# A change to a kernel

A Trainium2 kernel in raw Bass. Each change is traced through the code before it is run; then its result is given, and at the end why.

## The inputs

From the reference program:

~~~python
D_MODEL = 1024
BATCH = 1
SEQ = 2048
DEPTH = 1
CHUNK = 64
HEAD_DIM = 64
EPS = 1e-6
A_HEADS = 8
A_KV_HEADS = 2
A_GROUP = A_HEADS // A_KV_HEADS
WINDOW = 128
WINDOW_CHUNKS = WINDOW // CHUNK
B_HEADS = 8
Q_RANK = 256
KV_RANK = 128
IDX_HEADS = 4
IDX_DIM = 64
TOPK_MAX = 256
B_QBLOCK = 128
D_MIX = A_HEADS * HEAD_DIM + B_HEADS * HEAD_DIM
D_FF = -(-8 * D_MODEL // (3 * 256)) * 256
IN_SIZES = (A_HEADS * HEAD_DIM,
            A_KV_HEADS * HEAD_DIM,
            A_KV_HEADS * HEAD_DIM,
            Q_RANK,
            KV_RANK,
            IDX_DIM,
            IDX_HEADS)
D_IN = sum(IN_SIZES)
kernel_name = "hymba_swa_sink_dsa_alibi_sandwich_adaln"
_drawn_inputs = setup_inputs
def setup_inputs(seed: int = 0) -> dict:
    key = jax.random.key(seed)
    ks = jax.random.split(key, 20)
    f32 = jnp.float32
    def nrm(k, shape, scale):
        return jax.random.normal(k, shape, f32) * scale
    def gain(k, n):
        return 1.0 + 0.05 * jax.random.normal(k, (DEPTH, n), f32)
    return {
        "x": jax.random.normal(ks[0], (BATCH, SEQ, D_MODEL), f32),
        "c": jax.random.normal(ks[1], (BATCH, D_MODEL), f32),
        "w_ada": nrm(ks[2], (DEPTH, D_MODEL, 6 * D_MODEL), 0.5 * D_MODEL ** -0.5),
        "b_ada": nrm(ks[3], (DEPTH, 6 * D_MODEL), 0.01),
        "g_pre_mix": gain(ks[4], D_MODEL),
        "g_post_mix": gain(ks[5], D_MODEL),
        "w_in": nrm(ks[6], (DEPTH, D_MODEL, D_IN), D_MODEL ** -0.5),
        "q_norm_g": gain(ks[7], Q_RANK),
        "kv_norm_g": gain(ks[8], KV_RANK),
        "w_uq": nrm(ks[9], (DEPTH, Q_RANK, B_HEADS * HEAD_DIM), Q_RANK ** -0.5),
        "w_qidx": nrm(ks[10], (DEPTH, Q_RANK, IDX_HEADS * IDX_DIM), Q_RANK ** -0.5),
        "w_ukv": nrm(ks[11], (DEPTH, KV_RANK, 2 * HEAD_DIM), KV_RANK ** -0.5),
        "a_sinks": nrm(ks[12], (DEPTH, A_HEADS), 0.5),
        "w_o": nrm(ks[13], (DEPTH, D_MIX, D_MODEL), D_MIX ** -0.5),
        "g_pre_ffn": gain(ks[14], D_MODEL),
        "g_post_ffn": gain(ks[15], D_MODEL),
        "w_gate_up": nrm(ks[16], (DEPTH, D_MODEL, 2 * D_FF), D_MODEL ** -0.5),
        "w_down": nrm(ks[17], (DEPTH, D_FF, D_MODEL), D_FF ** -0.5),
    }
def setup_inputs(seed=0):
    import zlib
    import numpy as np
    out = dict(_drawn_inputs(seed))
    spreads = {}
    factors = {'g_post_mix': 3.341,
     'kv_norm_g': 4.01,
     'a_sinks': 8.0,
     'g_pre_ffn': 3.076,
     'g_post_ffn': 3.94}
    for name, (base, spread) in spreads.items():
        noise = np.random.default_rng([zlib.crc32(name.encode()), seed]).standard_normal(out[name].shape)
        drawn = base * np.exp(spread * noise) if base else spread * noise
        out[name] = __import__('jax').numpy.asarray(drawn.astype(out[name].dtype))
    for name, factor in factors.items():
        out[name] = (out[name] * factor).astype(out[name].dtype)
    return out
~~~

## The kernel

This version passes the check below. Parts that the changes do not touch are left out, as marked.

~~~python
from contextlib import ExitStack
import concourse.bass as bass
from concourse import mybir
F32 = mybir.dt.float32
F32R = mybir.dt.float32r
BF16 = mybir.dt.bfloat16
F16 = mybir.dt.float16
I32 = mybir.dt.int32
ALU = mybir.AluOpType
ACT = mybir.ActivationFunctionType
AX = mybir.AxisListType
P = 128
D = 1024
T = 2048
KD = D // P
CHUNK = 64
HD = 64
HEADS = 8
A_KV = 2
Q_RANK = 256
# ... lines 21 to 26 left out
NB = T // P
EPS = 1e-6
SCALE = HD ** -0.5
IDX_SCALE = IDX_HEADS ** -0.5 * HD ** -0.5
# ... lines 31 to 33 left out
BANK = 512
SLOPES = [2.0 ** (-8.0 * (h + 1) / HEADS) for h in range(HEADS)]
# ... lines 36 to 38 left out
def modulation(nc, w):
    with ExitStack() as ctx:
        def sb(name, shape, dt=F32):
            return ctx.enter_context(nc.sbuf_tensor(name, shape, dt))
        def sem(name):
            return ctx.enter_context(nc.semaphore(name))
        NCH = 6 * D // BANK
# ... lines 46 to 51 left out
        wada = sb("wada", [P, 2, KD, BANK])
# ... lines 53 to 56 left out
        ps = ctx.enter_context(nc.psum_tensor("mod_ps", [P, 2, BANK], F32))
# ... lines 58 to 68 left out
        def _(sp):
# ... lines 70 to 75 left out
            for n in range(NCH):
                if n >= 2:
                    sp.wait_ge(prod, n - 1)
                sp.dma_start(wada[:, n % 2], wa[:, :, n * BANK:(n + 1) * BANK]).then_inc(wada_in[n % 2], 16)
# ... lines 80 to 83 left out
        def _(act):
            act.wait_ge(small_in, 96)
            nc.scalar.activation(cth[:], ccol[:], ACT.Tanh, scale=0.5).then_inc(c_tanh, 1)
        @block.vector
        def _(dve):
            nc.vector.memset(ones[:], 1.0).then_inc(c_steps, 1)
            dve.wait_ge(small_in, 96)
            nc.vector.tensor_scalar(chalf[:], ccol[:], 0.5, None, ALU.mult).then_inc(c_steps, 1)
            dve.wait_ge(c_steps, 2)
            dve.wait_ge(c_tanh, 1)
            nc.vector.scalar_tensor_tensor(cact[:], cth[:], 1.0, chalf[:], ALU.add, ALU.mult).then_inc(c_steps, 1)
            dve.wait_ge(c_steps, 3)
            for k in range(KD):
                nc.vector.tensor_scalar(cwide[:, k, :], ones[:], cact[:, k:k + 1], None, ALU.mult).then_inc(wide, 1)
            for n in range(NCH):
                dve.wait_ge(prod, n + 1)
                nc.vector.tensor_tensor(mod[:, n * BANK:(n + 1) * BANK], ps[:, n % 2, :],
                                        brow[:, n * BANK:(n + 1) * BANK], ALU.add).then_inc(summed, 1)
            dve.wait_ge(summed, NCH)
            for half in range(2):
                sh, sc, gt = (mod[:, (3 * half + i) * D:(3 * half + i + 1) * D] for i in range(3))
                nc.vector.scalar_tensor_tensor(out[:, 3 * half, :], sc, 1.0, gains[:, 2 * half, :],
                                               ALU.add, ALU.mult).then_inc(scaled, 1)
                nc.vector.tensor_copy(out[:, 3 * half + 1, :], sh).then_inc(scaled, 1)
                nc.vector.tensor_tensor(out[:, 3 * half + 2, :], gt, gains[:, 2 * half + 1, :],
                                        ALU.mult).then_inc(scaled, 1)
        @block.tensor
        def _(pe):
            pe.wait_ge(wide, KD)
            for n in range(NCH):
# ... lines 114 to 116 left out
                for k in range(KD):
                    mm = nc.tensor.matmul(ps[:, n % 2, :], cwide[:, k, :], wada[:, n % 2, k, :],
                                          start=(k == 0), stop=(k == KD - 1))
                mm.then_inc(prod, 1)
# ... lines 121 to 126 left out
def mixing_steps():
    steps = ([("norm", 0), ("transposes", 0)] + [("proj", 0, c) for c in range(5)]
             + [("queries", "A", 0), ("gains", 0), ("latent", 0), ("latent_up", 0), ("norm", 1)])
# ... lines 130 to 136 left out
    for h in range(HEADS):
        steps.append(("head", "A", 0, h, None, range(0)))
        front_a(1, h)
    steps += [("queries", "A", 1), ("gains", 1), ("latent", 1), ("latent_up", 1), ("norm", 2)]
    for b in range(NB):
        nxt = b + 1 if b + 1 < NB else None
# ... lines 143 to 146 left out
        if not nxt:
            steps.append(("queries", "B", b))
        for h in range(HEADS if nxt else 0):
            steps.append(("head", "A", nxt, h, chosen, range(done, done + BESIDE_A[h])))
            done += BESIDE_A[h]
            if b + 2 < NB:
                front_a(b + 2, h)
            if h == 3:
                add(("queries", "B", b))
        for h in range(HEADS):
            steps.append(("head", "B", b, h, chosen, range(done, done + BESIDE_B[h])))
            done += BESIDE_B[h]
            if b + 2 < NB:
                add(*{0: [("queries", "A", b + 2), ("gains", b + 2)], 2: [("latent", b + 2)],
                      4: [("latent_up", b + 2)]}.get(h, []))
            if b + 3 < NB and h == 6:
# ... lines 163 to 166 left out
WORK_USES = {"transposes": lambda s: 2, "proj": lambda s: (s[2] + 1) % 2, "latent": lambda s: 2,
             "latent_up": lambda s: 1, "queries": lambda s: 1,
             "scores": lambda s: IDX_HEADS * len(key_chunks("B", s[1]))}
SPLITS = {"latent": 2, "latent_up": 3, "queries": 2}
def engine_order(engine):
    steps, beside = mixing_steps()
    out, late = [], []
    for s in steps:
        lag = LAG[engine].get(s[0], 0)
        if s in beside:
# ... lines 177 to 180 left out
            continue
# ... lines 182 to 189 left out
def key_tiles(kind, b):
    if kind == "B":
        return list(range(b + 1))
    return [b - 1, b] if b else [0]
def key_chunks(kind, b):
    cols = P * len(key_tiles(kind, b))
    return [(o, min(BANK, cols - o)) for o in range(0, cols, BANK)]
class Plan:
    def __init__(self):
        self.steps = mixing_steps()[0]
        self.heads = [s[1:4] for s in self.steps if s[0] == "head"]
        self.head_no = {h: i for i, h in enumerate(self.heads)}
        self.chunk0, self.group0 = [], []
        m = t = 0
        for kind, b, h in self.heads:
            self.chunk0.append(m)
            self.group0.append(t)
            m += len(key_chunks(kind, b))
            t += -(-len(key_tiles(kind, b)) // 4)
        self.chunk0.append(m)
        self.group0.append(t)
        self.work0, self.score0, self.split0 = {}, {}, {}
        u = r = v = 0
        for s in self.steps:
# ... lines 214 to 216 left out
            if s[0] == "scores":
                self.score0[s[1]] = r
                r += IDX_HEADS * len(key_chunks("B", s[1]))
# ... lines 220 to 222 left out
    def last_piece(self, kind, b):
        return self.chunk0[self.head_no[kind, b, HEADS - 1] + 1]
    def groups(self, i):
        tiles = key_tiles(*self.heads[i][0:2])
        return [tiles[j:j + 4] for j in range(0, len(tiles), 4)]
def mixing(nc, w):
    plan = Plan()
    with ExitStack() as ctx:
        def sb(name, shape, dt=F32):
            return ctx.enter_context(nc.sbuf_tensor(name, shape, dt))
        def psum(name, shape):
            return ctx.enter_context(nc.psum_tensor(name, shape, F32))
        def sem(name):
            return ctx.enter_context(nc.semaphore(name))
        w_in = sb("w_in", [P, KD, D_IN])
        w_uq = sb("w_uq", [P, Q_RANK // P, HEADS * HD])
        w_qi = sb("w_qi", [P, Q_RANK // P, IDX_HEADS * HD])
        w_uk2 = sb("w_uk2", [P, 2 * HD])
        w_uv = sb("w_uv", [P, HD])
# ... lines 242 to 244 left out
        sink = sb("sink", [P, HEADS])
        ident = sb("ident", [P, P])
        slope_id = sb("slope_id", [P, HEADS, P], F32R)
# ... lines 248 to 256 left out
        vb = sb("vb", [P, NB, HD])
        q_hi = {"A": sb("qa_hi", [P, HEADS, P], F32R), "B": sb("qb_hi", [P, HEADS, P], F32R)}
        q_lo = {"A": sb("qa_lo", [P, HEADS, P], F32R), "B": sb("qb_lo", [P, HEADS, P], F32R)}
# ... lines 260 to 266 left out
        kk = sb("kk", [P, 3, 2, HD])
# ... lines 268 to 272 left out
        relu = sb("relu", [P, 2, BANK])
# ... lines 274 to 277 left out
        powers = sb("powers", [P, 17])
        digit = sb("digit", [P, 17])
        cand = sb("cand", [P, 1], I32)
        above_it = sb("above_it", [P, 1], I32)
        unit = sb("unit", [P, 1])
        reject = sb("reject", [P, 1], I32)
        count = sb("count", [P, 1])
        need = sb("need", [P, 1])
        logit = sb("logit", [P, 2, T + 4])
        prob = sb("prob", [P, 2, T + 4])
# ... lines 288 to 302 stand in the diff
        x_loaded = sem("x_loaded")
        x_ssq = sem("x_ssq")
        x_rstd = sem("x_rstd")
        h_scaled = sem("h_scaled")
        h_ready = sem("h_ready")
        work_full = sem("work_full")
        work_free = sem("work_free")
        key_twice = sem("key_twice")
        raw_ready = sem("raw_ready")
        split_done = sem("split_done")
        lat_ssq = sem("lat_ssq")
        lat_rstd = sem("lat_rstd")
        lat_ready = sem("lat_ready")
        relu_used = sem("relu_used")
        piece_full = sem("piece_full")
# ... lines 318 to 331 stand in the diff
        block = ctx.enter_context(nc.Block())
        N_W = 11
        def bias_of(kind, b, o, n):
            if kind == "A":
                return bias_a[:, (P if b == 0 else 0) + o:][:, 0:n]
            if b < 2:
                return bias_v[:, 2 * P - P * (b + 1) + o:][:, 0:n]
            return bias_b[:, o:o + n]
        @block.sync
        def _(sp):
# ... lines 342 to 348 left out
            for i in range(2):
                sp.dma_start(w_uk2[:, i * HD:(i + 1) * HD], w["w_ukv"][:, 0:HD]).then_inc(weights_in, 16)
            sp.dma_start(w_uv[:], w["w_ukv"][:, HD:]).then_inc(weights_in, 16)
            sp.dma_start(gq[:], w["q_norm_g"].partition_broadcast(P)).then_inc(weights_in, 16)
            sp.dma_start(gkv[:], w["kv_norm_g"].partition_broadcast(P)).then_inc(weights_in, 16)
            sp.dma_start(sink[:], w["a_sinks"].partition_broadcast(P)).then_inc(weights_in, 16)
            def load_x(b):
                sp.wait_ge(work_full, plan.work0["transposes", b - 1] + 2)
                sp.dma_start(x_in[:], w["x"][b * P:(b + 1) * P, :]).then_inc(x_loaded, 16)
            for b in (1, 2):
                load_x(b)
            for i, (kind, b) in enumerate(OUT_ORDER):
                if kind == "A" and 1 <= b and b + 2 < NB:
                    load_x(b + 2)
                sp.wait_ge(o_copied, i + 1)
# ... lines 364 to 372 stand in the diff
            def link(ins):
                step[0] += 1
                ins.then_inc(pool_step, 1)
                pool.wait_ge(pool_step, step[0])
            link(nc.gpsimd.memset(ident[:], 0.0))
            nc.gpsimd.affine_select(out=ident[:], in_=ident[:], compare_op=ALU.not_equal, fill=1.0, base=0,
                                    pattern=[[-1, P]], channel_multiplier=1).then_inc(dist_made, 1)
            nc.gpsimd.iota(score[:], [[-1, T]], base=T - P, channel_multiplier=1,
                           allow_small_or_imprecise_dtypes=True).then_inc(dist_made, 1)
            link(nc.gpsimd.memset(neg_half[:], -0.5))
            pool.wait_ge(weights_in, 16 * N_W)
            for s in plan.steps:
                if s[0] not in ("norm", "gains"):
                    continue
# ... lines 387 to 392 left out
                for j, width in jobs:
                    link(nc.gpsimd.tensor_scalar(rstd[:, j:j + 1], ssq[:, j:j + 1], 1.0 / width, EPS,
                                                 ALU.mult, ALU.add))
                for j, width in jobs:
                    ins = nc.gpsimd.tensor_tensor(rstd[:, j:j + 1], rstd[:, j:j + 1], neg_half[:], ALU.pow)
                    if j == jobs[-1][0]:
                        ins.then_inc(out_ready, 1)
                    else:
                        link(ins)
# ... lines 402 to 405 left out
        def _(pe):
# ... lines 407 to 410 left out
            def transposes(s):
# ... lines 412 to 414 left out
                for half in range(2):
                    ps = next_work(u)
                    for j in range(4):
                        k = 4 * half + j
                        mm = nc.tensor.transpose(ps[:, j * P:(j + 1) * P], x_in[:, k * P:(k + 1) * P], ident[:])
                    mm.then_inc(work_full, 1)
                    u += 1
            def proj(s):
# ... lines 423 to 428 left out
                n0, n1 = c * BANK, min((c + 1) * BANK, D_IN)
                for k in range(KD) if c == 2 else range(4 * (part % 2), 4 * (part % 2) + 4):
                    mm = nc.tensor.matmul(ps[:, 0:n1 - n0], h_T[:, k, :], w_in[:, k, n0:n1],
                                          start=(k == 0), stop=(k == KD - 1))
                if part != 0 and part != 2:
                    mm.then_inc(work_full, 1)
            def latent(s):
# ... lines 436 to 439 left out
                for j in range(3):
                    nc.tensor.transpose(ps[:, j * P:(j + 1) * P], kk[:, j, :, :].rearrange("p a d -> p (a d)"),
                                        ident[:])
                pe.wait_ge(lat_ready, 2 * (b + 1))
                mm = nc.tensor.transpose(ps[:, 3 * P:4 * P], lat[:, Q_RANK:], ident[:])
                mm.then_inc(work_full, 1)
                ps = next_work(u + 1)
                for j in range(2):
                    mm = nc.tensor.transpose(ps[:, j * P:(j + 1) * P], lat[:, j * P:(j + 1) * P], ident[:])
                mm.then_inc(work_full, 1)
            def latent_up(s):
# ... lines 451 to 459 left out
                mm = nc.tensor.matmul(ps[:, 3 * P:3 * P + HD], latT[:, b % 2, 2, :], w_uv[:], start=True, stop=True)
                mm.then_inc(work_full, 1)
            def queries(s):
# ... lines 463 to 465 left out
                for n in range(4):
                    if kind == "A":
                        pe.wait_ge(work_free, plan.work0["proj", b, 0] + 1)
                        mm = nc.tensor.transpose(ps[:, n * P:(n + 1) * P], pj[:, n * P:(n + 1) * P], ident[:])
                        continue
                    for k in range(2):
                        mm = nc.tensor.matmul(ps[:, n * P:(n + 1) * P], w_uq[:, k, n * P:(n + 1) * P],
                                              latT[:, b % 2, k, :], start=(k == 0), stop=(k == 1))
                mm.then_inc(work_full, 1)
            def scores(s):
# ... lines 476 to 478 left out
                for o, n in key_chunks("B", b):
# ... lines 480 to 485 left out
            def piece(i, c):
                kind, b, h = plan.heads[i]
                g = h // (HEADS // A_KV)
                if c == 0 and h == 0:
                    last = ("latent_up", b) if kind == "A" else ("queries", "B", b)
                    pe.wait_ge(split_done, plan.split0[last] + SPLITS[last[0]])
                    if kind == "B" and b >= 2:
                        pe.wait_ge(bias_ready, b - 1)
                o, n = key_chunks(kind, b)[c]
# ... lines 495 to 498 left out
                if kind == "B":
                    spans = [(0, n, kb[:, o:o + n])]
                else:
                    spans = [(j * P, P, ka[:, g, t % 4, :]) for j, t in enumerate(key_tiles(kind, b))]
                for at, width, keys in spans:
                    out = ps[:, at:at + width]
                    nc.tensor.matmul(out, q_hi[kind][:, h, :], keys, start=True, stop=False)
                    nc.tensor.matmul(out, q_lo[kind][:, h, :], keys, start=False, stop=False)
                    mm = nc.tensor.matmul(out, slope_id[:, h, :], bias_of(kind, b, o, n)[:, at:at + width],
                                          start=False, stop=True)
                mm.then_inc(piece_full, 1)
            def transpose_group(i, g):
# ... lines 511 to 517 stand in the diff
                    c = (4 * g + j) * P
                    mm = nc.tensor.transpose(tbank[t % 2][:, j * P:(j + 1) * P], prob[:, i % 2, c:c + P], ident[:])
                mm.then_inc(pt_full, 1)
            def weighted_values(i, g):
                kind, b, h = plan.heads[i]
# ... lines 523 to 549 stand in the diff
            i = 0
            for s in plan.steps:
                if s[0] == "transposes":
                    transposes(s)
                elif s[0] == "proj":
                    proj(s)
                elif s[0] == "latent":
                    latent(s)
                elif s[0] == "latent_up":
                    latent_up(s)
                elif s[0] == "queries":
                    queries(s)
                elif s[0] == "scores":
                    scores(s)
# ... lines 564 to 570 stand in the diff
            def copy_out(out, src, scale=1.0):
                nc.scalar.activation(out, src, ACT.Copy, scale=scale).then_inc(work_free, 1)
            def pairs(ap):
                return ap.rearrange("p (j t) -> p j t", t=P)
            def norm(s):
                b = s[1]
                act.wait_ge(x_loaded, 16 * (b + 1))
                if b:
                    act.wait_ge(lat_rstd, b)
                    act.wait_ge(work_full, plan.work0["proj", b - 1, 4] + 1)
                nc.scalar.activation(squares, x_in[:], ACT.Square, accum_out=ssq[:, 0:1]).then_inc(x_ssq, 1)
            def transposes(s):
                u = plan.work0[s]
                for half in range(2):
                    act.wait_ge(work_full, u + half + 1)
                    copy_out(h_T[:, 4 * half:4 * half + 4, :], pairs(work[(u + half) % 2][:]))
            def proj(s):
# ... lines 588 to 592 left out
                if c == 0:
                    if b:
                        act.wait_ge(lat_ready, 2 * b)
                        act.wait_ge(work_full, plan.work0["queries", "A", b - 1] + 1)
                act.wait_ge(work_full, u + 1)
                n0, n1 = c * BANK, min((c + 1) * BANK, D_IN)
# ... lines 599 to 602 left out
                nc.scalar.activation(squares[:, 0:Q_RANK], pj[:, C_CQ:C_CQ + Q_RANK], ACT.Square,
                                     accum_out=ssq[:, 1:2]).then_inc(act_step, 1)
                act.wait_ge(act_step, b + 1)
                nc.scalar.activation(squares[:, 0:KV_RANK], pj[:, C_CKV:C_CKV + KV_RANK], ACT.Square,
                                     accum_out=ssq[:, 2:3]).then_inc(lat_ssq, 1)
                nc.scalar.activation(kk[:, 0:2, :, :],
                                     pj[:, C_KA:C_KA + P].rearrange("p (g d) -> p g d", g=2).unsqueeze(2)
                                     .to_broadcast([P, 2, 2, HD]), ACT.Copy).then_inc(key_twice, 1)
                nc.scalar.activation(kk[:, 2, :, :], pj[:, C_KI:C_KI + HD].unsqueeze(1).to_broadcast([P, 2, HD]),
                                     ACT.Copy).then_inc(key_twice, 1)
            def latent(s):
# ... lines 614 to 616 left out
                if b >= 4:
                    act.wait_ge(pv_done, plan.group0[plan.head_no["A", b - 3, HEADS - 1] + 1])
                nc.scalar.activation(va[:, b % 4, :], pj[:, C_VA:C_VA + P], ACT.Copy)
                if ("scores", b - 2) in plan.work0:
                    act.wait_ge(relu_used, plan.score0[b - 2] + IDX_HEADS * len(key_chunks("B", b - 2)))
                nc.scalar.activation(widx[:, b % 2, :], pj[:, C_WI:C_WI + IDX_HEADS], ACT.Copy, scale=IDX_SCALE)
# ... lines 623 to 627 left out
                nc.scalar.activation(ka[0:HD, :, b % 4, :], pairs(keys[0:HD, 0:2 * P]), ACT.Copy)
                nc.scalar.activation(ki[0:HD, b * P:(b + 1) * P], keys[0:HD, 2 * P:], ACT.Copy)
                nc.scalar.activation(k_hi[HD:P, 0:3, :], pairs(keys[HD:P, :]), ACT.Copy)
                nc.scalar.activation(raw[HD:P, 0:3, :], pairs(keys[HD:P, :]), ACT.Copy).then_inc(raw_ready, 1)
                copy_out(latT[:, b % 2, 2, :], ps[:, 3 * P:4 * P])
                act.wait_ge(work_full, u + 2)
                copy_out(latT[:, b % 2, 0:2, :], pairs(work[(u + 1) % 2][:, 0:2 * P]))
            def latent_up(s):
# ... lines 636 to 640 left out
                nc.scalar.activation(kb[0:HD, b * P:(b + 1) * P], ps[0:HD, 2 * P:3 * P], ACT.Copy)
                nc.scalar.activation(k_hi[HD:P, 0, :], ps[HD:P, 2 * P:3 * P], ACT.Copy)
                nc.scalar.activation(raw[HD:P, 2, :], ps[HD:P, 2 * P:3 * P], ACT.Copy)
                high_twice(qi_hi, pairs(ps[:, 0:2 * P]), 1.0)
                nc.scalar.activation(raw[:, 0:2, :], pairs(ps[:, 0:2 * P]), ACT.Copy).then_inc(raw_ready, 1)
                copy_out(vb[:, b, :], ps[:, 3 * P:3 * P + HD])
            def high_twice(dst, src, scale):
                for r in range(2):
                    for half in range(2):
                        nc.scalar.activation(dst[half * HD:(half + 1) * HD, r::2, :], src[r * HD:(r + 1) * HD],
                                             ACT.Copy, scale=scale)
            def queries(s):
# ... lines 653 to 658 left out
                src = pairs(work[u % 2][:])
                high_twice(q_hi[kind], src, SCALE)
                copy = nc.scalar.activation(raw[:], src, ACT.Copy, scale=SCALE)
# ... lines 662 to 664 left out
            def scores(s):
# ... lines 666 to 668 left out
                for o, n in key_chunks("B", b):
                    for h in range(IDX_HEADS):
                        act.wait_ge(work_full, u + 1)
                        if r >= 2:
                            act.wait_ge(relu_used, r - 1)
                        nc.scalar.activation(relu[:, r % 2, 0:n], work[u % 2][:, 0:n], ACT.Relu).then_inc(work_free, 1)
                        u += 1
                        r += 1
            def exponent(i):
                kind, b, h = plan.heads[i]
                n = P * len(key_tiles(kind, b)) + (kind == "A")
# ... lines 680 to 696 stand in the diff
                    if t >= 2:
                        act.wait_ge(pv_done, t - 1)
                    nc.scalar.activation(probT[:, t % 2, 0:n], tbank[t % 2][:, 0:n], ACT.Copy).then_inc(pt_ready, 1)
            def copy_output(i):
                kind, b, h = plan.heads[i]
# ... lines 702 to 721 stand in the diff
                if s[0] == "norm":
                    norm(s)
                elif s[0] == "transposes":
                    transposes(s)
                elif s[0] == "proj":
                    proj(s)
                elif s[0] == "latent":
                    latent(s)
                elif s[0] == "latent_up":
                    latent_up(s)
                elif s[0] == "queries":
                    queries(s)
                elif s[0] == "scores":
                    scores(s)
# ... lines 736 to 742 stand in the diff
            step = [0]
            def link(ins):
                step[0] += 1
                ins.then_inc(dve_step, 1)
                dve.wait_ge(dve_step, step[0])
            def norm(s):
                b = s[1]
                dve.wait_ge(x_rstd, b + 1)
                nc.vector.scalar_tensor_tensor(x_in[:], x_in[:], rstd[:, 0:1], pre[:, 0, :],
                                               ALU.mult, ALU.mult).then_inc(h_scaled, 1)
            def gains(s):
# ... lines 754 to 756 left out
                nc.vector.scalar_tensor_tensor(lat[:, 0:Q_RANK], pj[:, C_CQ:C_CQ + Q_RANK], rstd[:, 1:2], gq[:],
                                               ALU.mult, ALU.mult).then_inc(lat_ready, 1)
                nc.vector.scalar_tensor_tensor(lat[:, Q_RANK:], pj[:, C_CKV:C_CKV + KV_RANK], rstd[:, 2:3], gkv[:],
                                               ALU.mult, ALU.mult).then_inc(lat_ready, 1)
            def latent(s):
                b = s[1]
                dve.wait_ge(raw_ready, RAW_COUNT[s])
                low(ka[HD:P, :, b % 4, :], raw[HD:P, 0:2, :], k_hi[HD:P, 0:2, :])
                low(ki[HD:P, b * P:(b + 1) * P], raw[HD:P, 2, :], k_hi[HD:P, 2, :])
            def latent_up(s):
                b = s[1]
                dve.wait_ge(raw_ready, RAW_COUNT[s])
                low(kb[HD:P, b * P:(b + 1) * P], raw[HD:P, 2, :], k_hi[HD:P, 0, :])
                for r in range(2):
                    low(qi_lo[0:HD, r::2, :], raw[r * HD:(r + 1) * HD, 0:2, :], qi_hi[r * HD:(r + 1) * HD, r::2, :])
            def low(dst, whole, high):
                nc.vector.tensor_tensor(dst, whole, high.bitcast(F32), ALU.subtract).then_inc(split_done, 1)
            def queries(s):
                kind = s[1]
                dve.wait_ge(raw_ready, RAW_COUNT[s])
                for r in range(2):
                    low(q_lo[kind][0:HD, r::2, :], raw[r * HD:(r + 1) * HD],
                        q_hi[kind][r * HD:(r + 1) * HD, r::2, :])
            def scores(s):
# ... lines 781 to 783 left out
                for o, n in key_chunks("B", b):
                    for h in range(IDX_HEADS):
                        dve.wait_ge(work_free, u + 1)
                        wh = widx[:, b % 2, h:h + 1]
                        if h == 0:
                            ins = nc.vector.tensor_scalar(score[:, o:o + n], relu[:, r % 2, 0:n], wh, None, ALU.mult)
                        else:
                            ins = nc.vector.scalar_tensor_tensor(score[:, o:o + n], relu[:, r % 2, 0:n], wh,
                                                                 score[:, o:o + n], ALU.mult, ALU.add)
# ... lines 793 to 797 left out
                link(nc.vector.memset(score[0:CHUNK, L - CHUNK:L], LOWEST))
                link(nc.vector.memset(cand[:], 0))
            def reached(b, values, threshold):
                L = P * (b + 1)
                link(nc.vector.tensor_scalar(above[:, 0:L], values[:, 0:L], threshold, None,
                                             ALU.is_ge, ALU.add, accum_out=count[:]))
            def search(b, action):
# ... lines 805 to 807 left out
                if what in ("whole", "high"):
# ... lines 809 to 811 left out
                    link(nc.vector.tensor_scalar(reject[:], count[:], float(TOPK), bit, ALU.is_lt, ALU.mult))
                    link(nc.vector.scalar_tensor_tensor(cand[:], cand[:], following, reject[:],
                                                        ALU.bitwise_xor, ALU.bitwise_xor))
                elif what == "shorten":
                    link(nc.vector.tensor_copy(short[:, 0:L], score[:].bitcast(BF16)[:, 1:2 * L:2]))
                elif what == "rebase":
                    link(nc.vector.tensor_scalar(above_it[:], cand[:], 1, None, ALU.bitwise_xor))
                    link(nc.vector.tensor_tensor(unit[:], above_it[:].bitcast(F32), fcand, ALU.subtract))
                    link(nc.vector.tensor_scalar(digit[:], powers[:], unit[:], None, ALU.mult))
                    link(nc.vector.tensor_scalar(score[:, 0:L], score[:, 0:L], fcand, None, ALU.subtract))
                    link(nc.vector.tensor_copy(fcand, digit[:, 0:1]))
                elif what == "low":
                    reached(b, short, fcand)
                    following = 16 if j in (7, 15) else j + 1
                    link(nc.vector.scalar_tensor_tensor(reject[:].bitcast(F32), count[:], float(TOPK),
                                                        digit[:, j:j + 1], ALU.is_lt, ALU.mult))
                    link(nc.vector.scalar_tensor_tensor(fcand, fcand, digit[:, following:following + 1],
                                                        reject[:].bitcast(F32), ALU.add, ALU.subtract))
                elif what == "last_digits":
                    link(nc.vector.tensor_scalar(short[:, 0:L], score[:, 0:L], fcand, None, ALU.subtract))
                    link(nc.vector.tensor_copy(fcand, digit[:, 8:9]))
                else:
                    ties(b, j)
            def ties(b, part):
                L = P * (b + 1)
                thr = cand[:].bitcast(F32)
                if part == 0:
                    nc.vector.tensor_scalar(equal[:, 0:L], short[:, 0:L], thr, None, ALU.is_equal)
                    link(nc.vector.tensor_scalar(above[:, 0:L], short[:, 0:L], thr, None,
                                                 ALU.is_lt, ALU.add, accum_out=count[:]))
                    link(nc.vector.tensor_tensor_scan(rank[:, 0:L], equal[:, 0:L], equal[:, 0:L], 0.0,
                                                      ALU.add, ALU.max))
                    link(nc.vector.scalar_tensor_tensor(need[:], rank[:, L - 1:L], float(TOPK - L), count[:],
                                                        ALU.add, ALU.add))
                    return
                link(nc.vector.scalar_tensor_tensor(equal[:, 0:L], rank[:, 0:L], need[:], equal[:, 0:L],
                                                    ALU.is_gt, ALU.mult))
                link(nc.vector.tensor_tensor(above[:, 0:L], above[:, 0:L], equal[:, 0:L], ALU.add))
                if b > 2:
                    dve.wait_ge(piece_full, plan.last_piece("B", b - 1))
                nc.vector.scalar_tensor_tensor(bias_b[:, 0:L], above[:, 0:L], -BIG, ndist[:, T - L:],
                                               ALU.mult, ALU.add).then_inc(bias_ready, 1)
            def copy_piece(i, c):
                kind, b, h = plan.heads[i]
                o, n = key_chunks(kind, b)[c]
                m = plan.chunk0[i] + c
                if c == 0 and i >= 2:
                    dve.wait_ge(exp_done, i - 1)
                dve.wait_ge(piece_full, m + 1)
                nc.vector.tensor_scalar(logit[:, i % 2, o:o + n], lbank[m % 2][:, 0:n], 1.0, None,
                                        ALU.mult, ALU.max, accum_out=mx[:, i % 2, c:c + 1]).then_inc(piece_read, 1)
            def maximum(i):
                kind, b, h = plan.heads[i]
                cols = len(key_chunks(kind, b))
                if kind == "A":
                    L = P * len(key_tiles(kind, b))
                    nc.vector.tensor_copy(logit[:, i % 2, L:L + 1], sink[:, h:h + 1])
                    link(nc.vector.tensor_copy(mx[:, i % 2, cols:cols + 1], sink[:, h:h + 1]))
                    cols += 1
                dve.wait_ge(piece_read, plan.chunk0[i + 1])
# ... lines 872 to 880 stand in the diff
            dve.wait_ge(dist_made, 2)
            link(nc.vector.tensor_scalar(logit[:, 0, 0:T], score[:], -1.0, None, ALU.mult))
            link(nc.vector.tensor_tensor(score[:], score[:], logit[:, 0, 0:T], ALU.min))
            nc.vector.tensor_copy(ndist[:], score[:]).then_inc(consts, 1)
            link(nc.vector.tensor_copy(bias_a[:], score[:, T - 2 * P:]))
            link(nc.vector.tensor_copy(bias_v[:], score[:, T - 2 * P:]))
            nc.vector.memset(bias_a[CHUNK:P, 0:P].bitcast(F32), -BIG).then_inc(consts, 1)
            nc.vector.memset(bias_a[0:CHUNK, 0:CHUNK].bitcast(F32), -BIG).then_inc(consts, 1)
            nc.vector.memset(bias_a[0:CHUNK, 2 * P - CHUNK:].bitcast(F32), -BIG).then_inc(consts, 1)
# ... lines 890 to 892 left out
            for h in range(HEADS):
                nc.vector.tensor_scalar(slope_id[:, h, :], ident[:], SLOPES[h], None, ALU.mult).then_inc(consts, 1)
            dve.wait_ge(consts, N_CONST)
            i = 0
            for s in engine_order("vector"):
# ... lines 898 to 907 left out
                elif s[0] == "scores":
                    scores(s)
                elif s[0] == "head":
                    kind, b, h, chosen, actions = s[1:]
                    pieces = len(key_chunks(kind, b))
                    last = [] if not chosen or actions[-1] < len(SEARCH) - 1 else [actions[-1]]
                    actions = actions[0:len(actions) - len(last)] if chosen else []
                    for c in range(pieces):
                        for n in actions[c * len(actions) // pieces:(c + 1) * len(actions) // pieces]:
# ... lines 917 to 928 stand in the diff
        n += s[0] in SPLITS
        out[s] = n
    return out
RAW_COUNT = raw_counts()
OUT_ORDER = [("A", 0)] + [o for b in range(NB) for o in (("A", b + 1), ("B", b)) if o[1] < NB]
N_CONST = 25 + HEADS
def output_and_ffn(nc, w):
    NO = D // P
    HALF = KF // 2
    PANELS = NO + 2 * KF + 2 * NO
    with ExitStack() as ctx:
        def sb(name, shape, dt=F32):
            return ctx.enter_context(nc.sbuf_tensor(name, shape, dt))
        def psum(name, shape):
            return ctx.enter_context(nc.psum_tensor(name, shape, F32))
        def sem(name):
            return ctx.enter_context(nc.semaphore(name))
# ... lines 946 to 956 left out
        ident = sb("ident3", [P, P])
# ... lines 958 to 962 left out
        gbank = psum("gbank", [P, TOK])
        ubank = psum("ubank", [P, TOK])
        ybank = [psum("ybank0", [P, TOK]), psum("ybank1", [P, TOK])]
        tbank = [psum("tb0", [P, KD, P]), psum("tb1", [P, KD, P])]
# ... lines 967 to 1035 left out
        def _(pool):
            nc.gpsimd.memset(ident[:], 0.0).then_inc(pool_step, 1)
# ... lines 1038 to 1040 left out
            nc.gpsimd.affine_select(out=ident[:], in_=ident[:], compare_op=ALU.not_equal, fill=1.0, base=0,
                                    pattern=[[-1, P]], channel_multiplier=1).then_inc(consts, 1)
            with pool.Fori(0, NCHUNK * NORMS) as n:
                pool.wait_ge(sq_done, n + 1)
                nc.gpsimd.tensor_tensor(rstd[:], ssq[:], cols[:, 1:2], ALU.mult).then_inc(pool_step, 1)
# ... lines 1046 to 1050 left out
        def _(pe):
            def product(bank, slot, kt, hi, lo, k0, first, last):
                for k in range(kt):
                    rh, rl = hi[:, k0 + k, :], lo[:, k0 + k, :]
                    wh, wl = p_hi[:, slot, k, :], p_lo[:, slot, k, :]
                    nc.tensor.matmul(bank[:], wh, rh, start=(first and k == 0), stop=False)
                    nc.tensor.matmul(bank[:], wh, rl, start=False, stop=False)
                    mm = nc.tensor.matmul(bank[:], wl, rh, start=False, stop=(last and k == kt - 1))
                return mm.then_inc(panel_used, 1)
            def panel_wait(c, number):
                pe.wait_ge(panel_ready, c * PANELS + number + 1)
            def tokens_first(c, t, order):
                for k in range(KD):
                    mm = nc.tensor.transpose(tbank[t % 2][:, k, :], yT[:, k, t * P:(t + 1) * P], ident[:])
                mm.then_inc(t_full, 1)
# ... lines 1066 to 1068 left out
            with pe.Fori(0, NCHUNK) as c:
# ... lines 1070 to 1076 left out
                for t in range(TPC):
# ... lines 1078 to 1081 left out
                    for k in range(KD):
                        mm = nc.tensor.transpose(tbank[(t + 1) % 2][:, k, :], cur[:, k * P:(k + 1) * P], ident[:])
                    mm.then_inc(t_full, 1)
# ... lines 1085 to 1105 left out
        def _(act):
            def high_part(c, number, slot, kt, seen):
                act.wait_ge(raw_in[slot], 16 * seen)
                act.wait_ge(panel_used, c * PANELS + number + 1)
                nc.scalar.activation(p_hi[:, slot, 0:kt, :], raw[:, slot, 0:kt, :], ACT.Copy).then_inc(panel_high, 1)
            def empty_y(c, last_panel, out, s):
                used(act, c, last_panel)
                nc.scalar.activation(out, ybank[s][:], ACT.Copy).then_inc(y_given, 1)
            def square(src):
                nc.scalar.activation(sq_out, src, ACT.Square, accum_out=ssq[:]).then_inc(sq_done, 1)
            sq_out = th[:].bitcast(BF16)
            nc.scalar.sem_inc(y_given, 2)
            with act.Fori(0, NCHUNK) as c:
                act.wait_ge(mix_in, (c + 1) * 16)
                act.wait_ge(panel_used, c * PANELS + 2)
                nc.scalar.activation(x_hi[:], yT[:], ACT.Copy).then_inc(x_high, 1)
# ... lines 1122 to 1136 left out
                for t in range(TPC):
# ... lines 1138 to 1143 left out
                    nc.scalar.activation(x_hi[:, :, t * P:(t + 1) * P], tbank[(t + 1) % 2][:], ACT.Copy
                                         ).then_inc(x_high, 1)
                def tanh(j):
                    used(act, c, NO + 2 * j)
                    act.wait_ge(gated, 1 + c * KF + j)
                    nc.scalar.activation(th[:], gbank[:], ACT.Tanh, scale=0.5).then_inc(tanh_done, 1)
                def act_high_part(j):
                    act.wait_ge(act_made, 1 + c * KF + j + 1)
                    nc.scalar.activation(a_hi[:, bass.ds(j, 1), :].rearrange("p a n -> p (a n)"), act32[:],
                                         ACT.Copy).then_inc(act_high, 1)
# ... lines 1154 to 1181 left out
        def _(dve):
# ... lines 1183 to 1188 left out
            def scaled_rows(c, base, t, norm_no, bank, row, res_no):
# ... lines 1190 to 1192 left out
                nc.vector.scalar_tensor_tensor(cur[:], src, rstd[:], rows[:, row, :], ALU.mult, ALU.mult
# ... lines 1194 to 1203 left out
            with dve.Fori(0, NCHUNK) as c:
# ... lines 1205 to 1214 left out
                for t in range(TPC):
# ... lines 1216 to 1219 left out
                    nc.vector.scalar_tensor_tensor(cur[:], cur[:], rstd[:], rows[:, 1, :], ALU.mult, ALU.mult
# ... lines 1221 to 1227 left out
                def gate(j):
                    dve.wait_ge(tanh_done, c * KF + j + 1)
                    dve.wait_ge(act_ready, 1 + c * KF + j)
                    nc.vector.scalar_tensor_tensor(act32[:], th[:], 1.0, gbank[:], ALU.add, ALU.mult
                                                   ).then_inc(gated, 1)
                def times_up(j):
                    dve.wait_ge(gated, 1 + c * KF + j + 1)
                    used(dve, c, NO + 2 * j + 1)
                    nc.vector.scalar_tensor_tensor(act32[:], act32[:], 0.5, ubank[:], ALU.mult, ALU.mult
# ... lines 1237 to 1286 left out
~~~

## The check

Each version is built for the chip and then run in the instruction-level simulator with its race detector on. The run must end, and the outputs must be finite and agree with the reference within bounds. A version can fail by a data race, a semaphore race, a deadlock, NaN or inf, wrong values, a read of memory that it has not written, or a refusal by the build. The simulator fills memory that was never written with NaN and refuses most reads of bytes that still belong to an earlier tile. The race detector takes semaphore waits and drains, with what follows from them, as order. Queue order serves between TensorE's matmuls and transposes, except in the row-tile case below; on another engine it does not order a compute instruction's write after an earlier compute instruction's read, whatever the distance. It also counts as data races, when nothing orders them, two engines on one PSUM bank and 32-partition quadrant, reads included; two matmuls from different row tiles of one tiling mode into one bank and quadrant; and two Pool instructions in which different Q7 cores both read or both write the same 16 partitions, the cores being counted from each operand's start partition. A wait on an engine's compute instruction covers its earlier compute instructions. Most reads of SBUF or PSUM bytes last written under another tensor's name are refused, padding included.

## Change 1, to the kernel above

~~~diff
--- before.py
+++ after.py
@@ -288,15 +288,16 @@
         probT = sb("probT", [P, 2, BANK])
         mx = sb("mx", [P, 2, 5])
         negmax = sb("negmax", [P, 4])
-        total = sb("total", [P, 4])
-        rtotal = sb("rtotal", [P, 4])
-        oT = sb("oT", [P, 2, 4, P])
+        total = {"A": sb("total_a", [P, HEADS]), "B": sb("total_b", [P, HEADS])}
+        rtotal = sb("rtotal", [P, HEADS])
+        o_norm = sb("o_norm", [P, HEADS, HD])
+        oT = sb("oT", [P, 4, P])
         squares = h_T[:].rearrange("p k t -> p (k t)")
         short = rank[:].bitcast(BF16)
         work = [psum("work0", [P, BANK]), psum("work1", [P, BANK])]
         lbank = [psum("lbank0", [P, BANK]), psum("lbank1", [P, BANK])]
         tbank = [psum("tbank0", [P, BANK]), psum("tbank1", [P, BANK])]
-        obank = {"A": psum("obank_a", [P, 4, P]), "B": psum("obank_b", [P, 4, P])}
+        obank = {"A": psum("obank_a", [P, BANK]), "B": psum("obank_b", [P, BANK])}
         weights_in = sem("weights_in")
         dist_made = sem("dist_made")
         consts = sem("consts")
@@ -318,14 +319,14 @@
         piece_read = sem("piece_read")
         max_ready = sem("max_ready")
         exp_done = sem("exp_done")
-        total_inv = sem("total_inv")
-        prob_ready = sem("prob_ready")
         pt_full = sem("pt_full")
         pt_ready = sem("pt_ready")
         pv_done = sem("pv_done")
         bias_ready = sem("bias_ready")
+        o_scaled = sem("o_scaled")
+        o_turned = sem("o_turned")
         o_copied = sem("o_copied")
-        o_stored = [sem("o_stored_a"), sem("o_stored_b")]
+        o_stored = sem("o_stored")
         dve_step = sem("dve_step")
         pool_step = sem("pool_step")
         act_step = sem("act_step")
@@ -364,9 +365,8 @@
                 row0 = 0 if kind == "A" else HEADS * HD
                 sp.dma_start(
                     w["mixT"][row0:row0 + HEADS * HD, b * P:(b + 1) * P].rearrange("(j p) t -> p j t", p=P),
-                    oT[:, i % 2, :, :]).then_inc(o_stored[i % 2], 16)
-            for i in range(2):
-                sp.wait_ge(o_stored[i], 16 * NB)
+                    oT[:]).then_inc(o_stored, 16)
+            sp.wait_ge(o_stored, 16 * 2 * NB)
         @block.gpsimd
         def _(pool):
             step = [0]
@@ -511,7 +511,7 @@
                 tiles = plan.groups(i)[g]
                 t = plan.group0[i] + g
                 if g == 0:
-                    pe.wait_ge(prob_ready, i + 1)
+                    pe.wait_ge(exp_done, i + 1)
                 if t >= 2:
                     pe.wait_ge(pt_ready, t - 1)
                 for j in range(len(tiles)):
@@ -523,27 +523,38 @@
                 tiles = plan.groups(i)[g]
                 last = g == len(plan.groups(i)) - 1
                 t = plan.group0[i] + g
-                lo = HD * (h % 2)
                 pe.wait_ge(pt_ready, t + 1)
                 if g == 0 and h == 0 and b:
                     pe.wait_ge(o_copied, OUT_ORDER.index((kind, b - 1)) + 1)
                 for j, kt in enumerate(tiles):
                     v = vb[:, kt, :] if kind == "B" else va[:, kt % 4, HD * (h // 4):HD * (h // 4 + 1)]
-                    mm = nc.tensor.matmul(obank[kind][lo:lo + HD, h // 2, :], v, probT[:, t % 2, j * P:(j + 1) * P],
+                    mm = nc.tensor.matmul(obank[kind][:, h * HD:(h + 1) * HD], probT[:, t % 2, j * P:(j + 1) * P], v,
                                           start=(g == 0 and j == 0), stop=(last and j == len(tiles) - 1))
                 mm.then_inc(pv_done, 1)
+            def turn_output(i):
+                kind, b, h = plan.heads[i]
+                if h < HEADS - 1:
+                    return
+                pe.wait_ge(o_scaled, OUT_ORDER.index((kind, b)) + 1)
+                for j in range(4):
+                    mm = nc.tensor.transpose(obank[kind][:, j * P:(j + 1) * P],
+                                             o_norm[:, 2 * j:2 * j + 2, :].rearrange("p h d -> p (h d)"), ident[:])
+                mm.then_inc(o_turned, 1)
             def head(i):
-                pieces = len(key_chunks(*plan.heads[i][0:2])) if i < len(plan.heads) else 0
-                groups = len(plan.groups(i - 2)) if 2 <= i < len(plan.heads) + 2 else 0
+                n = len(plan.heads)
+                pieces = len(key_chunks(*plan.heads[i][0:2])) if i < n else 0
+                groups = len(plan.groups(i - 2)) if 2 <= i < n + 2 else 0
                 for c in range(max(pieces, groups, 1)):
                     if c < pieces:
                         piece(i, c)
                     if c < groups:
                         transpose_group(i - 2, c)
-                    if c == 0 and i >= 3:
+                    if c == 0 and 3 <= i < n + 3:
                         weighted_values(i - 3, len(plan.groups(i - 3)) - 1)
                     if 1 <= c < groups:
                         weighted_values(i - 2, c - 1)
+                if i >= 4:
+                    turn_output(i - 4)
             pe.wait_ge(weights_in, 16 * N_W)
             pe.wait_ge(dist_made, 2)
             pe.wait_ge(consts, N_CONST)
@@ -564,7 +575,7 @@
                 elif s[0] == "head":
                     head(i)
                     i += 1
-            for j in range(3):
+            for j in range(4):
                 head(i + j)
         @block.scalar
         def _(act):
@@ -680,17 +691,15 @@
                 act.wait_ge(max_ready, i + 1)
                 if i >= 2:
                     act.wait_ge(pt_full, plan.group0[i - 1])
+                if h == 0 and b:
+                    act.wait_ge(o_scaled, OUT_ORDER.index((kind, b - 1)) + 1)
                 nc.scalar.activation(prob[:, i % 2, 0:n], logit[:, i % 2, 0:n], ACT.Exp,
                                      bias=negmax[:, i % 4:i % 4 + 1],
-                                     accum_out=total[:, i % 4:i % 4 + 1]).then_inc(exp_done, 1)
-            def normalise(i):
-                kind, b, h = plan.heads[i]
-                n = P * len(key_tiles(kind, b))
-                act.wait_ge(total_inv, i + 1)
-                nc.scalar.activation(prob[:, i % 2, 0:n], prob[:, i % 2, 0:n], ACT.Copy,
-                                     scale=rtotal[:, i % 4:i % 4 + 1]).then_inc(prob_ready, 1)
-            def copy_transposed(i):
+                                     accum_out=total[kind][:, h:h + 1]).then_inc(exp_done, 1)
+            def copy_transposed(i, first):
                 for g, tiles in enumerate(plan.groups(i)):
+                    if (g < 2) != first:
+                        continue
                     t = plan.group0[i] + g
                     n = P * len(tiles)
                     act.wait_ge(pt_full, t + 1)
@@ -702,20 +711,20 @@
                 if h < HEADS - 1:
                     return
                 o = OUT_ORDER.index((kind, b))
-                act.wait_ge(pv_done, plan.group0[i + 1])
-                if o >= 2:
-                    act.wait_ge(o_stored[o % 2], 16 * (o // 2))
-                nc.scalar.activation(oT[:, o % 2], obank[kind][:], ACT.Copy).then_inc(o_copied, 1)
+                act.wait_ge(o_turned, o + 1)
+                if o:
+                    act.wait_ge(o_stored, 16 * o)
+                nc.scalar.activation(oT[:], pairs(obank[kind][:]), ACT.Copy).then_inc(o_copied, 1)
             def head(i):
                 n = len(plan.heads)
+                if i >= 5:
+                    copy_output(i - 5)
+                if 2 <= i < n + 2:
+                    copy_transposed(i - 2, True)
                 if 1 <= i <= n:
                     exponent(i - 1)
-                if i >= 3:
-                    copy_output(i - 3)
                 if 2 <= i < n + 2:
-                    copy_transposed(i - 2)
-                if 1 <= i <= n:
-                    normalise(i - 1)
+                    copy_transposed(i - 2, False)
             act.wait_ge(weights_in, 16 * N_W)
             i = 0
             for s in engine_order("scalar"):
@@ -736,7 +745,7 @@
                 elif s[0] == "head":
                     head(i)
                     i += 1
-            for j in range(3):
+            for j in range(5):
                 head(i + j)
         @block.vector
         def _(dve):
@@ -872,9 +881,18 @@
                 nc.vector.tensor_reduce(negmax[:, i % 4:i % 4 + 1], mx[:, i % 2, 0:cols], AX.X, ALU.max,
                                         negate=True).then_inc(max_ready, 1)
                 dve.wait_ge(max_ready, i + 1)
-            def invert_total(i):
-                dve.wait_ge(exp_done, i + 1)
-                nc.vector.reciprocal(rtotal[:, i % 4:i % 4 + 1], total[:, i % 4:i % 4 + 1]).then_inc(total_inv, 1)
+            def scale_output(i):
+                kind, b, h = plan.heads[i]
+                if h < HEADS - 1:
+                    return
+                o = OUT_ORDER.index((kind, b))
+                dve.wait_ge(pv_done, plan.group0[i + 1])
+                link(nc.vector.reciprocal(rtotal[:], total[kind][:]))
+                if o:
+                    dve.wait_ge(o_turned, o)
+                nc.vector.tensor_tensor(o_norm[:], obank[kind][:].rearrange("p (h d) -> p h d", d=HD),
+                                        rtotal[:].unsqueeze(2).to_broadcast([P, HEADS, HD]),
+                                        ALU.mult).then_inc(o_scaled, 1)
             dve.wait_ge(weights_in, 16 * N_W)
             for t in (*q_lo.values(), qi_lo):
                 nc.vector.memset(t[HD:P, :, :].bitcast(F32), 0.0).then_inc(consts, 1)
@@ -917,12 +935,13 @@
                             search(chosen, SEARCH[n])
                         copy_piece(i, c)
                     maximum(i)
-                    if i >= 1:
-                        invert_total(i - 1)
+                    if i >= 3:
+                        scale_output(i - 3)
                     for n in last:
                         search(chosen, SEARCH[n])
                     i += 1
-            invert_total(i - 1)
+            for j in range(3):
+                scale_output(i + j - 3)
 def raw_counts():
     out, n = {}, 0
     for s in mixing_steps()[0]:
~~~

### Trace

1. The diff, hunk by hunk.
 - Allocations: `total` becomes a dict of two [P, 8] tensors. `rtotal` becomes [P, 8]. `o_norm` [P, 8, 64] is new. `oT` loses its two slots. `obank` becomes [P, 512] per kind.
 - Semaphores: `total_inv` and `prob_ready` go. `o_scaled` and `o_turned` come. `o_stored` becomes one semaphore.
 - Sync queue: the store reads `oT[:]`, and the final wait is 16 * 32 = 512.
 - TensorE: `transpose_group` waits on `exp_done`. `weighted_values` swaps its operands and writes `obank[kind][:, h*64:(h+1)*64]`. `turn_output` is new and is called as `turn_output(i - 4)` at the end of `head(i)`. The tail has 4 trips.
 - ScalarE: `exponent` gains an `o_scaled` wait. `normalise` goes. `copy_transposed` is split in two. `copy_output` moves to `i - 5`. The tail has 5 trips.
 - VectorE: `invert_total` is replaced by `scale_output(i - 3)`, with a tail of 3 trips.

2. Space and shapes. Per partition, `oT` goes from 4096 to 2048 bytes and `o_norm` adds 2048. `total` and `rtotal` go from 32 to 96 bytes. Growth is about 64 bytes, so no sum is needed. PSUM keeps one 2 KiB bank per `obank`.

3. Is the swapped product right? The Trainium skill's TensorE page gives `lhsT.T @ rhs`. With lhsT = probT [keys, tokens] and rhs = v [keys, 64], the result is [tokens, 64], which matches the target. `turn_output` transposes heads 2j and 2j+1 into rows p = 64*(h%2)+d of block j. The store's `(j p) t` therefore has the same layout as before.

4. Does head h+1's `start=True` damage head h in the same bank? The skill's PSUM page says the flag clears bits over the bank and not data. The danger is therefore an open group. `head(i)` issues the last group of head i-3 at c == 0 and groups of head i-2 only at c >= 1, so groups of one kind do not interleave. The other kind has its own bank. Completed sums survive.

5. Are the operands of the new VectorE instructions legal? `tensor_tensor` takes one PSUM input (`obank`) and one SBUF input (`rtotal`), and it writes SBUF. The reciprocal is linked before that read. The columns of `total[kind]` are written by all eight `exponent` calls before the eighth head's products, which follow `exp_done` through transposes and copies. No unwritten read appears here.

6. Head numbering, needed for the waits. `mixing_steps` emits A0 heads first: i = 0..7. Then b = 0 has nxt = 1 and emits A1: i = 8..15, then B0: i = 16..23, then A2 from 24. `OUT_ORDER` is A0, A1, B0, A2, B1 and so on, so output numbers agree with completion order. A0 and A1 are two consecutive blocks of one kind; so are B14 and B15 at the end.

7. The new wait in `exponent`: `if h == 0 and b: act.wait_ge(o_scaled, OUT_ORDER.index((kind, b - 1)) + 1)`. For i = 8 (A, 1, 0) this is `o_scaled >= 1`. The first increment of `o_scaled` is in `scale_output(7)`, because heads 0 to 6 return at `if h < HEADS - 1`.
 VectorE calls `scale_output(i - 3)`, so `scale_output(7)` runs in head 10, after all `copy_piece(10, c)` and `maximum(10)`.
 Can VectorE get there? `copy_piece(10, 0)` begins with `if c == 0 and i >= 2: dve.wait_ge(exp_done, i - 1)`, which is `exp_done >= 9`. `exp_done` is incremented once per `exponent`, so 9 needs `exponent(8)`. That call is the one waiting for `o_scaled >= 1`.

8. Test whether anything breaks the ring. ScalarE issues `exponent(8)` in its `head(9)`, and its queue stops at the wait, so `exponent(9)` cannot supply the ninth increment. The printed increments of `exp_done` are on the Exp activation only. VectorE's head order is that of its counter `i`; a lag of the other steps would not put `scale_output(7)` before `copy_piece(10, 0)`, since both are in the same head step. The wait itself guards logit slot 10 % 2 = 0, which `exponent(8)` reads, so it is not passed early. ScalarE waits for VectorE's head 10, and VectorE's head 10 waits for ScalarE. The ring is closed.

9. A second place: `weighted_values` keeps `if g == 0 and h == 0 and b: pe.wait_ge(o_copied, ...)`. A1 has tiles [0, 1], one group, so `weighted_values(8, 0)` is issued at c == 0 of TensorE's `head(11)`, waiting for `o_copied >= 1`. That increment is in `copy_output(7)`, which waits `act.wait_ge(o_turned, o + 1)`, i.e. `o_turned >= 1`. `turn_output(7)` is the only source of that first increment, and it runs at the end of the same `head(11)`, after the blocked wait. This is an independent ring: TensorE waits on ScalarE, which waits on a later TensorE instruction.

10. Do middle blocks show the same? For A2, i = 24: A1's last head is 15, scaled in VectorE head 18 and turned in TensorE head 19. `exponent(24)` is in ScalarE head 25, and the first A2 product in TensorE head 27. Both are satisfied well ahead. At the end, `exponent` for B15's head 0 follows B14's head 7 directly, and the ring of step 7 repeats. B15 has 16 tiles, 4 groups, so its group 0 is issued at c == 1 of `head(i)` with i - 2 its first head, still before the turn of B14.

11. The remaining places, briefly. `oT` with one slot: ScalarE waits `o_stored >= 16 * o` before output o, and only one store is in flight, so the count is exact. `prob` reuse is covered by `pt_full` at `group0[i - 1]`. The split of `copy_transposed` keeps order: for up to two groups the second call does nothing. The DVE read of `obank` follows `pv_done`, the PE transposes follow `o_scaled`, and the ScalarE copy follows `o_turned`, so the bank is handed over in order.

12. Weighing. The data path, layout and bank use come out right. Two waits do not: step 7's ring is met first, at VectorE head 10, and step 9's would stop TensorE at head 11 even without it. Both follow from program order alone, so they hold on every schedule. The run is forecast to stop for ever at the boundary of A0 and A1.

Verdict before the run: it deadlocks (chance of passing: 2 in 100).

### Result

The version deadlocked.

~~~text
DeadlockException: Deadlock detected!
simulate(): machine quiescent with 21 timeline(s) still parked — deadlock:
  core 0 I-12398: parked on SemWait { wait: SyncWait { sync_type: semaphore, id: 130, ant_name: Some("exp_done"), wait_mode: sem_ge_imm, wait_value: Some(9), wait_reg: None }, receive_overhead_ns: 11 }
  core 0 I-291: parked on SemWait { wait: SyncWait { sync_type: semaphore, id: 137, ant_name: Some("o_copied"), wait_mode: sem_ge_imm, wait_value: Some(1), wait_reg: None }, receive_overhead_ns: 0 }
  core 0 I-427: parked on SemWait { wait: SyncWait { sync_type: semaphore, id: 123, ant_name: Some("lat_ssq"), wait_mode: sem_ge_imm, wait_value: Some(3), wait_reg: None }, receive_overhead_ns: 35 }
[cut]
~~~

## Trying a fix

Steps 7 and 9 found it: `exp_done` 9 is VectorE's wait, `o_copied` 1 TensorE's; `lat_ssq` 3 likely follows; the list is cut. Step 10's B14/B15 rings too vanish when sums and banks alternate by output number, since `OUT_ORDER` puts same-slot outputs one block apart.

~~~diff
--- before.py
+++ after.py
@@ -289,5 +289,5 @@
         mx = sb("mx", [P, 2, 5])
         negmax = sb("negmax", [P, 4])
-        total = {"A": sb("total_a", [P, HEADS]), "B": sb("total_b", [P, HEADS])}
+        total = [sb("total0", [P, HEADS]), sb("total1", [P, HEADS])]
         rtotal = sb("rtotal", [P, HEADS])
         o_norm = sb("o_norm", [P, HEADS, HD])
@@ -298,5 +298,5 @@
         lbank = [psum("lbank0", [P, BANK]), psum("lbank1", [P, BANK])]
         tbank = [psum("tbank0", [P, BANK]), psum("tbank1", [P, BANK])]
-        obank = {"A": psum("obank_a", [P, BANK]), "B": psum("obank_b", [P, BANK])}
+        obank = [psum("obank0", [P, BANK]), psum("obank1", [P, BANK])]
         weights_in = sem("weights_in")
         dist_made = sem("dist_made")
@@ -525,9 +525,10 @@
                 t = plan.group0[i] + g
                 pe.wait_ge(pt_ready, t + 1)
-                if g == 0 and h == 0 and b:
-                    pe.wait_ge(o_copied, OUT_ORDER.index((kind, b - 1)) + 1)
+                o = OUT_ORDER.index((kind, b))
+                if g == 0 and h == 0 and o >= 2:
+                    pe.wait_ge(o_copied, o - 1)
                 for j, kt in enumerate(tiles):
                     v = vb[:, kt, :] if kind == "B" else va[:, kt % 4, HD * (h // 4):HD * (h // 4 + 1)]
-                    mm = nc.tensor.matmul(obank[kind][:, h * HD:(h + 1) * HD], probT[:, t % 2, j * P:(j + 1) * P], v,
+                    mm = nc.tensor.matmul(obank[o % 2][:, h * HD:(h + 1) * HD], probT[:, t % 2, j * P:(j + 1) * P], v,
                                           start=(g == 0 and j == 0), stop=(last and j == len(tiles) - 1))
                 mm.then_inc(pv_done, 1)
@@ -536,7 +537,8 @@
                 if h < HEADS - 1:
                     return
-                pe.wait_ge(o_scaled, OUT_ORDER.index((kind, b)) + 1)
+                o = OUT_ORDER.index((kind, b))
+                pe.wait_ge(o_scaled, o + 1)
                 for j in range(4):
-                    mm = nc.tensor.transpose(obank[kind][:, j * P:(j + 1) * P],
+                    mm = nc.tensor.transpose(obank[o % 2][:, j * P:(j + 1) * P],
                                              o_norm[:, 2 * j:2 * j + 2, :].rearrange("p h d -> p (h d)"), ident[:])
                 mm.then_inc(o_turned, 1)
@@ -692,9 +694,10 @@
                 if i >= 2:
                     act.wait_ge(pt_full, plan.group0[i - 1])
-                if h == 0 and b:
-                    act.wait_ge(o_scaled, OUT_ORDER.index((kind, b - 1)) + 1)
+                o = OUT_ORDER.index((kind, b))
+                if h == 0 and o >= 2:
+                    act.wait_ge(o_scaled, o - 1)
                 nc.scalar.activation(prob[:, i % 2, 0:n], logit[:, i % 2, 0:n], ACT.Exp,
                                      bias=negmax[:, i % 4:i % 4 + 1],
-                                     accum_out=total[kind][:, h:h + 1]).then_inc(exp_done, 1)
+                                     accum_out=total[o % 2][:, h:h + 1]).then_inc(exp_done, 1)
             def copy_transposed(i, first):
                 for g, tiles in enumerate(plan.groups(i)):
@@ -715,5 +718,5 @@
                 if o:
                     act.wait_ge(o_stored, 16 * o)
-                nc.scalar.activation(oT[:], pairs(obank[kind][:]), ACT.Copy).then_inc(o_copied, 1)
+                nc.scalar.activation(oT[:], pairs(obank[o % 2][:]), ACT.Copy).then_inc(o_copied, 1)
             def head(i):
                 n = len(plan.heads)
@@ -888,8 +891,8 @@
                 o = OUT_ORDER.index((kind, b))
                 dve.wait_ge(pv_done, plan.group0[i + 1])
-                link(nc.vector.reciprocal(rtotal[:], total[kind][:]))
+                link(nc.vector.reciprocal(rtotal[:], total[o % 2][:]))
                 if o:
                     dve.wait_ge(o_turned, o)
-                nc.vector.tensor_tensor(o_norm[:], obank[kind][:].rearrange("p (h d) -> p h d", d=HD),
+                nc.vector.tensor_tensor(o_norm[:], obank[o % 2][:].rearrange("p (h d) -> p h d", d=HD),
                                         rtotal[:].unsqueeze(2).to_broadcast([P, HEADS, HD]),
                                         ALU.mult).then_inc(o_scaled, 1)
~~~

Output o now waits for output o - 2, whose last head is 8o - 9: scaled in VectorE head 8o - 6, copied in ScalarE head 8o - 4. Its first Exp is in head 8o + 1 and its first product in head 8o + 2 or later, so both rings open, B15's included. Space is unchanged: two sums, two banks. The risk is a race or a wait in left-out lines that the deadlock hid; a pass is likely. Chance of passing: 87 in 100.

The patched version passed the check.

The pass confirms that the patched version ends with right values and no race reported; it was not run on a chip. It cures both rings and gives up nothing of the change; no run tested either ring's edits alone. "`o_copied` 1 TensorE's" is false: TensorE gets no further than `pe.wait_ge(exp_done, i + 1)` in head 10, so that park is likely the sync queue's. `exp_done` 9 fits VectorE and TensorE alike. The `lat_ssq` reading guessed at left-out lines.

## Why change 1 failed

The rule comes from the code: each engine runs its queue in order, so a wait fed only by work queued behind that wait's own result never ends. Before the change, `total` had four slots by head and `exponent` had no wait for a whole block's output.

A chip would hang as well: the Trainium skill's page on debugging hangs names unsatisfiable semaphore waits as a cause.

The trace in hindsight. The forecast of a deadlock was right, and steps 7 and 8 decided it.

Step 9's second ring is real in the code but was not reached: TensorE gets no further than `transpose_group(8, 0)` in head 10, before head 11. The patched version lacks it, because A1 has o = 1 and skips the wait.

The `o_copied` line was safe in the kernel before the change: `copy_output(7)` waited there only for `pv_done`, which TensorE gives in its head 10, before head 11. Step 10's end ring, B14 to B15, was not reached either and is likewise absent from the patched version, where the two blocks use different sums and banks. The waits and increments of step 7's ring are all in printed lines.

To carry over. When a per-block result gains later pipeline stages, find where two blocks that share its buffers run closest together, here two of one kind back to back. There, check that the reuse wait of the new block's first head is not fed by an instruction queued behind work that needs that head.
